# A change to a kernel

A Trainium2 kernel in raw Bass. Each change is traced through the code before it is run; then its result is given, and at the end why.

## The inputs

From the reference program:

~~~python
D_MODEL = 1024
BATCH = 1
SEQ = 512
DEPTH = 2
GLA_HEADS = 4
GLA_DK = 64
GLA_DV = 128
GLA_GATE_RANK = 16
GLA_GATE_TEMP = 16.0
GLA_CHUNK = 64
NSA_HEADS = 8
NSA_KV_GROUPS = 2
NSA_HPG = NSA_HEADS // NSA_KV_GROUPS
NSA_DH = 64
NSA_CMP_BLOCK = 32
NSA_CMP_STRIDE = 16
NSA_CMP_HIDDEN = 128
NSA_SEL_BLOCK = 64
NSA_TOPN = 16
NSA_WINDOW = 512
NSA_QBLOCK = 128
NSA_BRANCHES = 3
SGU_WIDTH = 2 * D_MODEL
SGU_GROUPS = 8
SGU_CHUNK = 128
FFN_HIDDEN = 4 * D_MODEL
NORM_EPS = 1e-6
NEG_BIG = -1e30
POS_BIG = 1e30
EVEN_PROJ_SIZES = (GLA_HEADS * GLA_DK, GLA_HEADS * GLA_DK, GLA_HEADS * GLA_DV, GLA_GATE_RANK, GLA_HEADS * GLA_DV, NSA_HEADS * NSA_DH, NSA_KV_GROUPS * NSA_DH, NSA_KV_GROUPS * NSA_DH, NSA_KV_GROUPS * NSA_DH, NSA_KV_GROUPS * NSA_DH, NSA_KV_GROUPS * NSA_DH, NSA_KV_GROUPS * NSA_DH, NSA_HEADS * NSA_BRANCHES)
EVEN_PROJ_WIDTH = sum(EVEN_PROJ_SIZES)
EVEN_MIX_WIDTH = GLA_HEADS * GLA_DV + NSA_HEADS * NSA_DH
DEPTH_2 = 1
GRID_W = 64
HEAD_DIM = 64
def setup_inputs(seed=0):
    out = dict(first_inputs(seed))
    for name, value in second_inputs(seed + 1).items():
        if name != "x":
            out[name + "_2"] = value
    return out
def setup_inputs(seed=0):
    import zlib
    import numpy as np
    out = dict(_drawn_inputs(seed))
    spreads = {}
    factors = {'nsa_gate_b': 4.689,
     'o_ln_g': 3.8,
     'o_ln_b': 22.564,
     'ln0_b_2': 2.8,
     'b_in_2': 8.0,
     'na_rpb_2': 42.814,
     'swa_sink_2': 64.0,
     'b_out_2': 3.355,
     'ln1_b_2': 2.782,
     'b_ff1_2': 6.871,
     'b_ff2_2': 3.332,
     'ln2_b_2': 2.795}
    for name, (base, spread) in spreads.items():
        noise = np.random.default_rng([zlib.crc32(name.encode()), seed]).standard_normal(out[name].shape)
        drawn = base * np.exp(spread * noise) if base else spread * noise
        out[name] = jnp.asarray(drawn.astype(out[name].dtype))
    for name, factor in factors.items():
        out[name] = (out[name] * factor).astype(out[name].dtype)
    return out
~~~

## The kernel

This version passes the check below. Parts that the changes do not touch are left out, as marked.

~~~python
from contextlib import ExitStack
import numpy as np
import concourse.bass as bass
from concourse import mybir
F32 = mybir.dt.float32
F32R = mybir.dt.float32r
BF16 = mybir.dt.bfloat16
ACT = mybir.ActivationFunctionType
ALU = mybir.AluOpType
AX = mybir.AxisListType
P = 128
T = 512
TB = T // P
D = 1024
KC = D // P
FF = 4 * D
RING = 4
AHEAD = 3
NEG = -1e30
# ... lines 20 to 29 stand in the diff
for _name, _n in STAGES:
    BASE[_name] = NP
# ... lines 32 to 38 left out
CON, NC = {}, 0
# ... lines 40 to 43 left out
ITEM, NI = {}, 0
for _name, _n in [("prep0", 8), ("gla", 4), ("nsa", 4), ("sgu", 16), ("ln0", 8), ("na", 4), ("swa", 4), ("mixed", 8), ("ln1", 8)]:
    ITEM[_name] = NI
    NI += _n
UNITS = []
# ... lines 49 to 53 left out
U_NA = len(UNITS)
# ... lines 55 to 68 left out
def panel_reader(n):
    for name, first, count in [(s, BASE[s], c) for s, c in STAGES]:
        if first <= n < first + count:
            i = n - first
            if name.startswith("ffn"):
                return "act" if i % 16 < 8 else "dve"
            if name == "sgu_in":
# ... lines 76 to 82 stand in the diff
    _r = panel_reader(_n)
    for _e in READS:
        READS[_e].append(READS[_e][-1] + (_r == _e))
# ... lines 86 to 93 stand in the diff
        sems = {}
        def sem(name):
            if name not in sems:
                sems[name] = ctx.enter_context(nc.semaphore(name))
            return sems[name]
        place = [16512]
# ... lines 100 to 107 left out
        raw = keep("raw", [P, RING, KC * P])
        ring = keep("ring", [P, RING, 2, KC * P], F32R)
# ... lines 110 to 115 stand in the diff
        vecs = keep("vecs", [P, NV])
        cons = keep("cons", [P, NC])
# ... lines 118 to 120 left out
        stat = keep("stat", [P, 16, 16])
# ... lines 122 to 124 left out
        def at(name, shape, kb, dt=F32):
            assert shared + int(kb * 1024) + int(np.prod(shape[1:])) * 4 <= nc.sbuf_usable_end, name
            return nc.alloc_sbuf_tensor_at(name, shape, dt, offset=shared + int(kb * 1024))
        xb = at("xb", [P, KC, 2, T], 0, F32R)
        acc = at("acc", [P, KC, T], 32)
# ... lines 130 to 140 left out
        g_r = at("g_r", [P, 4, T], 64)
        n_q = at("n_q", [P, 4, T], 16)
# ... lines 143 to 153 stand in the diff
        c_w2 = at("c_w2", [P, 2, HD], 78.75)
        c_pos = at("c_pos", [P, 2, CMP_BLOCK], 79.25)
        g_wg = at("g_wg", [16, 2 * P], 80)
        n_gate = at("n_gate", [P, TB, 24], 79.5)
        n_p = at("n_p", [P, 2, T], 48)
        n_pt = at("n_pt", [P, 2, T], 52)
        n_o = at("n_o", [P, TB, 8, HD], 56)
# ... lines 161 to 181 left out
        ps = [ctx.enter_context(nc.psum_tensor(f"ps{i}", [P, T], F32)) for i in range(8)]
        ident = cons[:, CON["ident"]:CON["ident"] + P]
# ... lines 184 to 189 left out
        hi_done, lo_done = sem("hi_done"), sem("lo_done")
        panel_done = sem("panel_done")
        taken = {"act": sem("act_taken"), "dve": sem("dve_taken")}
        setup = sem("setup")
        def act_split(act, n, more=0, panels_more=0):
            m = n + AHEAD
            if m >= NP:
                return
            act.wait_ge(landed[m % RING], 16 * (m // RING + 1) + more)
            if m >= RING:
                act.wait_ge(panel_done, m - RING + 1 + panels_more)
            nc.scalar.activation(ring[:, m % RING, 0], raw[:, m % RING], ACT.Copy).then_inc(hi_done, 1)
        def dve_split(dve, n, more=0):
            m = n + AHEAD
            if m >= NP:
                return
            dve.wait_ge(hi_done, m + 1 + more)
# ... lines 207 to 216 stand in the diff
                pe_free(pe, n, free_more)
            pe.wait_ge(lo_done, n + 1 + more)
            bank = ps[BANK[n]] if bank is None else bank
            blocks = list(blocks)
            for i, k in enumerate(blocks):
                if ready is not None:
                    pe.wait_ge(ready[0], ready[1] + k + 1)
                for w, xx in ((0, 0), (0, 1), (1, 0)):
                    mm = nc.tensor.matmul(bank[:, :], ring[:, n % RING, w, k * P:(k + 1) * P], operand[:, k, xx],
                                          start=(i == 0 and w == 0 and xx == 0),
                                          stop=(i == len(blocks) - 1 and w == 1))
            if last:
                mm.then_inc(panel_done, 1)
# ... lines 230 to 237 left out
            act.wait_ge(sem("xf_ready"), i + 1)
# ... lines 239 to 241 left out
            nc.gpsimd.tensor_tensor(dst[:, 1], src, dst[:, 0].bitcast(F32), ALU.subtract).then_inc(sem("xlo_ready"), 1)
        def xf_free(dve, i):
            if i >= 4:
                dve.wait_ge(sem("xlo_ready"), i - 3)
        def item_ready(name):
            return (sem("xlo_ready"), ITEM[name])
        def act_square(act, i, k, src):
            if 8 * i + k >= 2:
                act.wait_ge(sem("sq_summed"), 8 * i + k - 1)
            nc.scalar.activation(sq[:, k % 2], src, ACT.Square).then_inc(sem("sq_ready"), 1)
        def act_squares(act, i, src, wait=None):
# ... lines 253 to 257 left out
        def act_sd(act, i, eps, src=None):
# ... lines 259 to 268 left out
        def pe_square(pe, i, k):
            pe.wait_ge(sem("sq_ready"), 8 * i + k + 1)
            pe_sum(pe, sq[:, k % 2], k).then_inc(sem("sq_summed"), 1)
# ... lines 272 to 282 left out
            mm.then_inc(sem("spread"), 1)
# ... lines 284 to 287 left out
            dve.wait_ge(sem("spread"), SPREAD[name] + 1)
# ... lines 289 to 301 left out
            dve.wait_ge(sem("spread"), SPREAD[name] + 1)
# ... lines 303 to 308 left out
                    .then_inc(sem("xf_ready"), 1)
# ... lines 310 to 347 left out
        def act_items(act, name, dst, src, n=KC, first=0):
            for k in range(n):
                act_item(act, ITEM[name] + k, dst[:, first + k], src(ITEM[name] + k))
        def pool_items(pool, name, dst, src, n=KC, first=0):
# ... lines 352 to 367 left out
        def dve_ln(dve, chain, m, name, g, src=h):
# ... lines 369 to 371 left out
            dve.wait_ge(sem("spread"), SPREAD[f"mean{m}"] + 1)
# ... lines 373 to 382 left out
                                               op0=ALU.mult, op1=ALU.mult).then_inc(sem("xf_ready"), 1)
# ... lines 384 to 386 left out
                act.wait_ge(sem("xf_ready"), i + 1)
# ... lines 388 to 513 left out
                pe.wait_ge(sem("at_out"), u_)
# ... lines 515 to 530 left out
        def pe_attention(pe, first, last, probs, turned, beside=None):
            for i in range(first, last + 2):
                if i < last:
                    pe_scores(pe, i)
                if beside is not None:
                    beside(i - first)
                if first <= i - 1 < last:
                    pe_turn(pe, i - 1, probs)
                if i - 2 >= first:
                    pe_values(pe, i - 2, turned)
        NMAX, SUM, SINK, DEN, REC, WGT = range(6)
        def act_attention(act, first, last, probs, turned, beside=None):
            for i in range(first, last + 2):
                if i < last:
                    kind, g, p, t, k0, nk, head = UNITS[i]
                    s = i % 4
                    act.wait_ge(sem("at_max"), i + 1)
                    if i >= 2:
                        act.wait_ge(sem("at_turn"), i - 1)
                    src = a_s[:, i % 2, 0:nk] if kind == "na" else ps[4 + i % 2][:, 0:nk]
                    nc.scalar.activation(probs[:, i % 2, 0:nk], src, ACT.Exp, bias=stat[:, NMAX, s:s + 1],
                                         accum_out=stat[:, SUM, s:s + 1]).then_inc(sem("at_probs"), 1)
                    if kind == "swa":
                        nc.scalar.activation(stat[:, SINK, s:s + 1], col("sink", head), ACT.Exp,
                                             bias=stat[:, NMAX, s:s + 1]).then_inc(sem("at_sink"), 1)
                if first <= i - 1 < last:
                    nk = UNITS[i - 1][5]
                    act.wait_ge(sem("at_turn"), i)
                    if i >= 3:
                        act.wait_ge(sem("at_values"), i - 2)
                    nc.scalar.activation(turned[:, (i - 1) % 2, 0:nk], ps[6 + (i - 1) % 2][:, 0:nk], ACT.Copy)\
                        .then_inc(sem("at_turned"), 1)
                if beside is not None:
                    beside(i - first)
        def dve_attention(dve, chain, first, last, o, beside=None):
            for i in range(first, last + 2):
# ... lines 567 to 587 left out
                if i - 2 >= first:
                    w = i - 2
                    kind, g, p, t, k0, nk, head = UNITS[w]
                    s = w % 4
                    dve.wait_ge(sem("at_values"), w + 1)
                    den = stat[:, SUM, s:s + 1]
                    if kind == "swa":
                        dve.wait_ge(sem("at_sink"), w - U_SWA + 1)
                        chain(nc.vector.tensor_tensor(stat[:, DEN, s:s + 1], den, stat[:, SINK, s:s + 1], ALU.add))
                        den = stat[:, DEN, s:s + 1]
                    chain(nc.vector.reciprocal(stat[:, REC, s:s + 1], den))
                    res = ps[2][:, 0:HD]
                    dst = o[:, t, head]
# ... lines 601 to 608 stand in the diff
                        nc.vector.tensor_scalar(dst, res, stat[:, REC, s:s + 1], None, ALU.mult)\
                            .then_inc(sem("at_out"), 1)
                if beside is not None:
                    beside(i - first)
        def pe_outs(pe, o, count, wait):
            pe.wait_ge(*wait)
            for k in range(4):
                i = count + k
                if i >= 2:
                    pe.wait_ge(sem("xf_out"), i - 1)
                for t in range(TB):
                    mm = nc.tensor.transpose(ps[4 + i % 2][:, t * P:(t + 1) * P], o[:, t, k * P:(k + 1) * P], ident)
                mm.then_inc(sem("outs_turned"), 1)
        def dve_outs(dve, name, count, scale=None):
            for k in range(4):
                i = ITEM[name] + k
                xf_free(dve, i)
                dve.wait_ge(sem("outs_turned"), count + k + 1)
                bank = ps[4 + (count + k) % 2][:, :]
                if scale is None:
                    ins = nc.vector.tensor_copy(xf[:, i % 4], bank)
# ... lines 630 to 632 left out
                ins.then_inc(sem("xf_ready"), 1)
                dve.wait_ge(sem("xf_ready"), i + 1)
                dve.sem_inc(sem("xf_out"), 1)
# ... lines 636 to 650 left out
                pe.wait_ge(sem("v_done"), v - 1)
# ... lines 652 to 658 left out
                .then_inc(sem("v_done"), 1)
        M0, M2 = BASE["mix0_in"], BASE["mix2_in"]
        block = ctx.enter_context(nc.Block())
        @block.sync
        def _(sp):
# ... lines 664 to 669 left out
            def turn(first):
                for s in range(RING):
                    sp.wait_ge(lo_done, first + s - RING + 1)
# ... lines 673 to 676 left out
            for n in range(NP // RING * RING, NP):
                sp.wait_ge(lo_done, n - RING + 1)
                sp.dma_start(raw[:, n % RING], stream[n]).then_inc(landed[n % RING], 16)
# ... lines 680 to 683 left out
        @block.gpsimd
# ... lines 685 to 708 stand in the diff
            pool.memset(acc[:, :, :], 0.0).then_inc(sem("acc_zero"), 1)
            pool_residual(pool, 1)
            pool.wait_ge(sem("h_ready"), 2 * KC)
            pool.dma_start(gb[:, :, :], ln_gb).then_inc(sem("sgu_in"), 16)
            pool.dma_start(wst[:, :, :], w_s).then_inc(sem("wst_in"), 16)
            pool.dma_start(bs[:, :], b_s).then_inc(sem("sgu_in"), 16)
# ... lines 715 to 717 left out
            for t in range(TB):
                pool.wait_ge(sem("vn_ready"), t + 1)
                if t == 0:
                    pool.wait_ge(sem("sgu_in"), 32)
# ... lines 722 to 758 left out
        def _(pe):
# ... lines 760 to 775 left out
                pe.wait_ge(sem("v_done"), 4)
# ... lines 777 to 799 left out
                        pe.wait_ge(sem("gla_out_taken"), 2 * (t - 2) + odd + 1)
# ... lines 801 to 812 left out
            for i in range(23):
# ... lines 814 to 825 left out
                        gla_increment(c)
# ... lines 827 to 888 stand in the diff
            pe_spread(pe, "post1")
            B = BASE["sgu_in"]
# ... lines 891 to 898 left out
            pe_pair(pe, B, (sem("pre_lo"), KC), lambda k: pe_square(pe, 4, k))
# ... lines 900 to 931 left out
                             (sem("xlo_ready"), ITEM["sgu"] + KC * half) if k == 0 else None)
# ... lines 933 to 936 left out
            pe_ffn(pe, "ffn1", (sem("pre_lo"), 2 * KC), lambda k: pe_square(pe, 6, k), norm=7)
# ... lines 938 to 948 left out
            pe.wait_ge(sem("v_done"), 10)
# ... lines 950 to 965 left out
            pe_outs(pe, a_o[:, :, :, :].rearrange("p t h d -> p t (h d)"), 8, (sem("at_out"), U_SWA))
            pe.wait_ge(sem("xf_out"), 12)
            pe.wait_ge(sem("v_done"), 11)
# ... lines 969 to 973 left out
            pe_outs(pe, w_o[:, :, :, :].rearrange("p t h d -> p t (h d)"), 12, (sem("at_out"), NU))
# ... lines 975 to 994 left out
        def _(act):
# ... lines 996 to 1004 left out
            def copy_out(n, dst, func=ACT.Copy, **kw):
                act.wait_ge(panel_done, n + 1)
                return nc.scalar.activation(dst, ps[BANK[n]][:, :], func, **kw).then_inc(taken["act"], 1)
# ... lines 1008 to 1042 left out
                        .then_inc(sem("gla_out_taken"), 1)
            for i in range(23):
# ... lines 1045 to 1083 left out
                if i == 19:
                    act.wait_ge(sem("gla_ssq"), TB)
# ... lines 1086 to 1112 stand in the diff
            act_ffn(act, "ffn0", norm=3)
            act.wait_ge(sem("corrected"), 1)
# ... lines 1115 to 1118 left out
            for i in range(2 * KC):
                act_split(act, B + i)
                act.wait_ge(taken["dve"], READS["dve"][B + i + 1])
                if i >= 2:
                    act.wait_ge(sem("vt_turn"), i - 1)
                nc.scalar.activation(sq[:, i % 2], xf[:, 2 + i % 2], ACT.Gelu_apprx_tanh).then_inc(sem("v_gelu"), 1)
# ... lines 1125 to 1166 left out
            def beside(i, first, count, take):
                if i < NA_UNITS:
                    for b in blocks_beside(i, count, NA_UNITS):
                        if b % KC == 0:
                            act_split(act, first + b // KC)
                        if b % KC == KC - 1:
                            take(b // KC)
# ... lines 1174 to 1204 left out
                act.wait_ge(sem("xf_ready"), i + 1)
                nc.scalar.activation(h[:, k], tile(i), ACT.Identity, bias=col("ln2_b", k)).then_inc(sem("y_ready"), 1)
        @block.vector
        def _(dve):
# ... lines 1209 to 1257 left out
                dve.wait_ge(sem("gla_out_taken"), 2 * t + 2)
# ... lines 1259 to 1261 left out
            def gla_norm(t):
                v = g_o[:, t].rearrange("p (h d) -> p h d", h=4)
                nc.vector.tensor_tensor(v, v, stat[:, 4, 4 * t:4 * t + 4].unsqueeze(2).to_broadcast([P, 4, P]),
                                        ALU.mult).then_inc(sem("gla_o_ready"), 1)
            for i in range(23):
# ... lines 1267 to 1275 left out
                    for c in range(2 * (i - 12), min(2 * (i - 12) + 2, 2 * TB - 1)):
                        gla_step(c)
# ... lines 1278 to 1283 stand in the diff
                    for t in range(TB):
                        gla_norm(t)
# ... lines 1286 to 1350 stand in the diff
            dve.wait_ge(sem("acc_zero"), 1)
            dve_ffn(dve, "ffn0")
# ... lines 1353 to 1369 left out
                    dve.wait_ge(sem("spread"), SPREAD["pre2"] + 1)
# ... lines 1371 to 1399 left out
            dve.wait_ge(sem("sgu_in"), 32)
# ... lines 1401 to 1409 left out
                nc.vector.tensor_tensor(u[:, k], u[:, k], sq[:, k % 2], ALU.mult).then_inc(sem("xf_ready"), 1)
# ... lines 1411 to 1443 left out
            def beside(i, first, count):
                if i < NA_UNITS:
                    for b in blocks_beside(i, count, NA_UNITS):
                        if b % KC == 0:
                            dve_split(dve, first + b // KC)
# ... lines 1449 to 1481 left out
                    .then_inc(sem("xf_ready"), 1)
# ... lines 1483 to 1485 left out
            for k in range(KC):
                dve_split(dve, B + k)
                dve.wait_ge(panel_done, B + k + 1)
                nc.vector.tensor_tensor(h[:, k], h[:, k], ps[(B + k) % 4][:, :], ALU.add).then_inc(taken["dve"], 1)
            dve_ln(dve, chain, 1, "ln1", "ln1_g")
            for k in range(KC):
                dve.wait_ge(sem("ln_h"), KC + k + 1)
                ins = nc.vector.tensor_scalar(acc[:, k], h[:, k], ALPHA, col("b_ff2", k), ALU.mult, ALU.add)
            chain(ins)
            dve_ffn(dve, "ffn2")
            dve_ln(dve, chain, 2, None, "ln2_g", acc)
def packed(inputs):
    f = {k: np.asarray(v) for k, v in inputs.items()}
    def panels(w, cols=None):
# ... lines 1500 to 1505 stand in the diff
    def ffn(w1, w2):
        parts = []
        for g in range(FF // D):
            parts += [panels(w1[:, g * D:(g + 1) * D]), panels(w2[g * D:(g + 1) * D])]
        return parts
    r = np.arange
    w = f["e_w_in"][0]
    misc = np.concatenate([1024 + r(32), 2832 + r(24), 2728 + r(72)])
    even = np.concatenate([misc, r(0, 1024), r(1040, 1552), paired(1552), r(2064, 2832)])
    w2 = f["w_in_2"][0]
    two = np.concatenate([r(0, 1536), paired(1536), r(2048, 2304)])
    gates = np.concatenate([np.concatenate([2304 + c * P + r(P), 3328 + c * P + r(P)]) for c in range(KC)])
    gp = panels(w2, gates)
# ... lines 1519 to 1525 stand in the diff
        return v.reshape(-1, P).T
    gate_b = np.zeros((P, 1), np.float32)
# ... lines 1528 to 1556 left out
        for half in (0, ROPE_HALF):
            rope[hd + half:hd + half + ROPE_HALF, 0] = np.cos(ang).T
            rope[hd + half:hd + half + ROPE_HALF, 1] = np.sin(ang).T
    pos = np.tile(f["nsa_cmp_pos"][0].transpose(2, 0, 1), (2, 1, 1))
# ... lines 1561 to 1565 left out
        row, cc = divmod(p, NA_W)
# ... lines 1567 to 1590 left out
~~~

## The check

Each version is built for the chip and then run in the instruction-level simulator with its race detector on. The run must end, and the outputs must be finite and agree with the reference within bounds. A version can fail by a data race, a semaphore race, a deadlock, NaN or inf, wrong values, a read of memory that it has not written, or a refusal by the build. The simulator fills memory that was never written with NaN and refuses most reads of bytes that still belong to an earlier tile.

## Change 1, to the kernel above

~~~diff
--- before.py
+++ after.py
@@ -20,10 +20,12 @@
 HD = 64
 GLA_CHUNK = 64
 CMP_BLOCK, CMP_STRIDE, N_CMP = 32, 16, 31
+CMP_STEP = 8
+CMP_STEPS = 2 * CMP_BLOCK // CMP_STEP
 NA_W, NA_ROWS, NA_KW = 64, 8, 16
 ROPE_HALF = 8
 ALPHA = float(2.0 ** 0.25)
-STAGES = [("mix0_in", 23), ("mix0_out", 8), ("ffn0", 64), ("sgu_in", 32), ("sgu_out", 16), ("ffn1", 64),
+STAGES = [("mix0_in", 23), ("mix0_gla", 4), ("mix0_nsa", 4), ("ffn0", 64), ("sgu_in", 32), ("sgu_out", 16), ("ffn1", 64),
           ("mix2_in", 18), ("mix2_gate", 16), ("mix2_branch", 8),
           ("mix2_out", 8), ("ffn2", 64)]
 BASE, NP = {}, 0
@@ -76,7 +78,7 @@
                 return "dve"
             if name == "sgu_out":
                 return "act" if i < 8 else "dve"
-            return "dve" if name in ("mix2_branch", "mix2_out") else "act"
+            return "dve" if name in ("mix0_nsa", "mix2_branch", "mix2_out") else "act"
     raise AssertionError(n)
 READS = {"act": [0], "dve": [0]}
 for _n in range(NP):
@@ -86,8 +88,15 @@
 NA_UNITS = U_SWA - U_NA
 BESIDE = set(range(BASE["mix2_in"] + 12, BASE["mix2_branch"]))
 BANK = [n % 2 if n in BESIDE else n % 4 for n in range(NP)]
+BANKS = [{b} for b in BANK]
+for _j in range(4):
+    BANKS[BASE["mix0_gla"] + _j] = {0, 1}
+    BANKS[BASE["mix0_nsa"] + _j] = {2 * (_j % 2), 2 * (_j % 2) + 1}
 def blocks_beside(i, count, units):
     return range(i * count * KC // units, (i + 1) * count * KC // units)
+CMP_AT = {"blocks": 0, "hidden": 2, "gelu": 31, "turn": 33, "copy": 34, "kv": 35, "kv_copy": 36}
+SCORE_AT = (38, 45)
+OUT_AT = [52 + 2 * i for i in range(6)]
 NA_END = [next(i for i in range(NA_UNITS) if KC * c + KC - 1 in blocks_beside(i, 6, NA_UNITS)) for c in range(6)]
 def build(nc, stream, x, vec, con, rope, cmp_pos, cmp_w1, cmp_w2, gate_w, ln_gb, w_s, b_s, rpb, out, stop=None):
     with ExitStack() as ctx:
@@ -110,6 +119,7 @@
         xf_at = place[0]
         xf = keep("xf", [P, 4, T])
         sq = keep("sq", [P, 2, T])
+        diag_at = place[0]
         diag = keep("diag", [P, TB, P])
         rs = keep("rs", [P, T])
         misc = keep("misc", [P, T])
@@ -143,11 +153,13 @@
         n_c = at("n_c", [P, 2, T], 72)
         n_k = at("n_k", [P, 2, T], 24)
         n_v = at("n_v", [P, 2, TB, P], 28)
-        c_w1 = [at("c_w1k", [P, CMP_BLOCK, P], 32), at("c_w1v", [P, CMP_BLOCK, P], 48)]
-        c_bl = at("c_bl", [P, 2, CMP_BLOCK, 32], 64)
-        c_s = at("c_s", [P, 2, TB, 4, 32], 32)
-        c_e = at("c_e", [P, 2, TB, 4, 32], 36)
-        c_pt = at("c_pt", [P, 2, TB, P], 40)
+        c_w1 = at("c_w1", [P, 2, CMP_STEP, P], 64)
+        c_bl = nc.alloc_sbuf_tensor_at("c_bl", [P, 2, CMP_STEP, 2 * 32], F32, offset=diag_at)
+        c_hg = at("c_hg", [HD, 2, P], 81)
+        c_s = at("c_s", [P, 2, TB, 4, 32], 64)
+        c_e = at("c_e", [P, 2, TB, 4, 32], 68)
+        c_pt = at("c_pt", [P, 2, TB, P], 72)
+        c_x = at("c_x", [P, 2, 4, HD], 64)
         c_g = at("c_g", [P, 2, 2, 32], 76)
         c_kc = at("c_kc", [P, 32], 76.5)
         c_vbd = at("c_vbd", [P, 2, 4, HD], 76.75)
@@ -207,10 +219,11 @@
             nc.vector.tensor_tensor(ring[:, m % RING, 1], raw[:, m % RING], ring[:, m % RING, 0].bitcast(F32),
                                     ALU.subtract).then_inc(lo_done, 1)
         def pe_free(pe, n, more=0):
-            before = [m for m in range(max(0, n - 8), n) if BANK[m] == BANK[n]]
-            if before:
-                r = panel_reader(before[-1])
-                pe.wait_ge(taken[r], READS[r][before[-1] + 1] + more)
+            for bank in sorted(BANKS[n]):
+                before = [m for m in range(max(0, n - 8), n) if bank in BANKS[m]]
+                if before:
+                    r = panel_reader(before[-1])
+                    pe.wait_ge(taken[r], READS[r][before[-1] + 1] + more)
         def pe_panel(pe, n, operand, ready=None, more=0, free_more=0, blocks=range(KC), bank=None, free=True,
                      last=True):
             if free:
@@ -601,8 +614,13 @@
                     if kind in ("sel", "win"):
                         gate = n_gate[:, t, 3 * head + (1 if kind == "sel" else 2):3 * head + (2 if kind == "sel" else 3)]
                         chain(nc.vector.tensor_tensor(stat[:, WGT, s:s + 1], stat[:, REC, s:s + 1], gate, ALU.mult))
-                        if w >= 1:
-                            dve.wait_ge(sem("at_out"), w)
+                        if kind == "sel":
+                            nc.vector.tensor_scalar(dst, res, stat[:, WGT, s:s + 1], None, ALU.mult)\
+                                .then_inc(sem("at_out"), 1)
+                            if beside is not None:
+                                beside(i - first)
+                            continue
+                        dve.wait_ge(sem("at_out"), w)
                         nc.vector.scalar_tensor_tensor(out=dst, in0=res, scalar=stat[:, WGT, s:s + 1], in1=dst,
                                                        op0=ALU.mult, op1=ALU.add).then_inc(sem("at_out"), 1)
                     else:
@@ -685,24 +703,32 @@
         def _(pool):
             chain = Chain(pool, "pool_chain")
             pool.dma_start(g_wg[:, :], gate_w).then_inc(sem("gate_w_in"), 16)
-            pool.dma_start(c_w2[:, :, :], cmp_w2).then_inc(sem("cmp_in0"), 16)
-            pool.dma_start(c_pos[:, :, :], cmp_pos).then_inc(sem("cmp_in0"), 16)
+            pool.dma_start(c_w2[:, :, :], cmp_w2).then_inc(sem("cmp_in"), 16)
+            pool.dma_start(c_pos[:, :, :], cmp_pos).then_inc(sem("cmp_in"), 16)
             pool.memset(g_at[:, :, :, :], 0.0)
             pool.memset(g_ke[:, :, :, :, :], 0.0).then_inc(sem("gla_zero"), 1)
             pool_items(pool, "prep0", xa, tile)
+            pool.wait_ge(sem("spread"), 1)
+            pool.memset(c_bl[:, :, :, :], 0.0).then_inc(sem("cmp_zero"), 1)
+            pool.memset(c_vbd[:, :, :, :], 0.0).then_inc(sem("cmp_zero"), 1)
             pool.wait_ge(sem("gla_scores_out"), 8)
+            pool.wait_ge(sem("cmp_zero"), 2)
             for r in (0, HD):
                 v = g_at[r:r + HD, :, :, r:r + HD].rearrange("p a t i -> p (a t) i")
                 pool.affine_select(out=v, in_=v, compare_op=ALU.is_ge, fill=0.0, base=0,
                                    pattern=[[0, 4 * TB], [1, HD]], channel_multiplier=-1)\
                     .then_inc(sem("gla_masked"), 1)
-            pool.wait_ge(sem("gla_out_taken"), 2 * TB)
-            pool.dma_start(c_w1[0][:, :, :], cmp_w1[0]).then_inc(sem("cmp_in0"), 16)
-            pool.wait_ge(sem("outs_turned"), 4)
-            pool.dma_start(c_w1[1][:, :, :], cmp_w1[1]).then_inc(sem("cmp_in1"), 16)
+            pool.wait_ge(sem("xf_ready"), ITEM["gla"] + 4)
+            def load_w1(q):
+                i, first = divmod(q * CMP_STEP, CMP_BLOCK)
+                pool.dma_start(c_w1[:, q % 2], cmp_w1[i][:, first:first + CMP_STEP])\
+                    .then_inc(sem(f"cmp_w1_in{q % 2}"), 16)
+            load_w1(0)
+            load_w1(1)
             pool_items(pool, "gla", xb, tile, 4)
-            pool.memset(c_g[:, :, :, :], 0.0).then_inc(sem("cmp_zero"), 1)
-            pool.memset(c_vbd[:, :, :, :], 0.0).then_inc(sem("cmp_zero"), 1)
+            for q in range(2, CMP_STEPS):
+                pool.wait_ge(sem("cmp_hidden"), q - 1)
+                load_w1(q)
             pool_items(pool, "nsa", xb, tile, 4, 4)
             pool_residual(pool, 0)
             pool.wait_ge(sem("h_ready"), KC)
@@ -827,62 +853,115 @@
                 if i in (16, 17):
                     gla_output(2 * (i - 16))
                     gla_output(2 * (i - 16) + 1)
+                if i == 19:
+                    pe.wait_ge(sem("gla_out_taken"), 2 * TB)
+                    for t in range(TB):
+                        mm = nc.tensor.transpose(ps[4][:, t * P:(t + 1) * P], misc[:, t * P:(t + 1) * P], ident)
+                    mm.then_inc(sem("gates_turned"), 1)
+            pe.wait_ge(sem("gates_out"), 1)
             pe.wait_ge(sem("gla_out_taken"), 2 * TB)
             pe_value(pe, 20)
             pe_outs(pe, g_o, 0, (sem("gla_o_ready"), TB))
             pe_value(pe, 22)
-            pe.wait_ge(sem("xf_out"), 4)
-            for i in range(2):
-                pe.wait_ge(sem(f"cmp_in{i}"), 16 if i else 48)
-                pe.wait_ge(sem("cmp_blocks"), i + 1)
+            def gla_out_block(b):
+                n, k = BASE["mix0_gla"] + b // KC, b % KC
+                if k == 0:
+                    pe_free(pe, n)
+                    pe.wait_ge(lo_done, n + 1)
+                    if b == 0:
+                        pe.wait_ge(sem("xlo_ready"), ITEM["gla"] + 4)
+                for w, xx in ((0, 0), (0, 1), (1, 0)):
+                    mm = nc.tensor.matmul(ps[k // 4][:, :], ring[:, n % RING, w, k * P:(k + 1) * P],
+                                          xb[:, k % 4, xx], start=(k % 4 == 0 and w == 0 and xx == 0),
+                                          stop=(k % 4 == 3 and w == 1))
+                if k == KC - 1:
+                    mm.then_inc(panel_done, 1)
+            def cmp_hidden(q):
+                pe.wait_ge(sem("cmp_blocks"), q + 1)
+                pe.wait_ge(sem(f"cmp_w1_in{q % 2}"), 16 * (q // 2 + 1))
+                i, first = divmod(q * CMP_STEP, CMP_BLOCK)
+                for pos in range(CMP_STEP):
+                    mm = nc.tensor.matmul(ps[3][0:HD, i * P:(i + 1) * P], c_bl[:, q % 2, pos], c_w1[:, q % 2, pos],
+                                          start=(first + pos == 0), stop=(first + pos == CMP_BLOCK - 1))
+                mm.then_inc(sem("cmp_hidden"), 1)
+            def cmp_turn():
+                pe.wait_ge(sem("cmp_gelu"), 1)
+                for i in range(2):
+                    mm = nc.tensor.transpose(ps[3][:, i * HD:(i + 1) * HD], c_hg[:, i], ident[0:HD, 0:HD])
+                mm.then_inc(sem("cmp_turned"), 1)
+            def cmp_kv():
+                pe.wait_ge(sem("cmp_copied"), 1)
                 for g in range(2):
-                    for pos in range(CMP_BLOCK):
-                        mm = nc.tensor.matmul(ps[2 * i + g][:, 0:N_CMP], c_w1[i][HD * g:HD * g + HD, pos],
-                                              c_bl[HD * g:HD * g + HD, i, pos, 0:N_CMP], start=(pos == 0),
-                                              stop=(pos == CMP_BLOCK - 1))
-                    mm.then_inc(sem("cmp_hidden"), 1)
-            pe.wait_ge(sem("cmp_gelu"), 4)
-            for g in range(2):
-                mm = nc.tensor.matmul(ps[4][HD * g:HD * g + HD, 0:32], c_w2[:, 0], c_g[:, 0, g], start=True, stop=True)
-            mm.then_inc(sem("cmp_kv"), 1)
-            for g in range(2):
-                for j in range(4):
-                    mm = nc.tensor.matmul(ps[5][32 * j:32 * j + 32, g * HD:(g + 1) * HD], c_g[:, 1, g], c_w2[:, 1],
-                                          start=True, stop=True)
-            mm.then_inc(sem("cmp_kv"), 1)
-            pe.wait_ge(sem("cmp_kv_ready"), 2)
-            for g in range(2):
+                    mm = nc.tensor.matmul(ps[3][HD * g:HD * g + HD, 0:32], c_w2[:, 0], c_g[:, 0, g], start=True,
+                                          stop=True)
+                for g in range(2):
+                    for j in range(4):
+                        mm = nc.tensor.matmul(ps[3][32 * j:32 * j + 32, P + g * HD:P + (g + 1) * HD], c_g[:, 1, g],
+                                              c_w2[:, 1], start=True, stop=True)
+                mm.then_inc(sem("cmp_kv"), 1)
+            def cmp_score(g):
+                if g == 0:
+                    pe.wait_ge(sem("cmp_kv_ready"), 1)
+                else:
+                    pe.wait_ge(sem("cmp_probs_turned"), 1)
                 r = slice(HD * g, HD * g + HD)
                 for t in range(TB):
                     for j in range(4):
-                        mm = nc.tensor.matmul(ps[6 + g][:, (4 * t + j) * 32:(4 * t + j + 1) * 32],
+                        mm = nc.tensor.matmul(ps[3][:, (4 * t + j) * 32:(4 * t + j + 1) * 32],
                                               n_q[r, j, t * P:(t + 1) * P], c_kc[r, :], start=True, stop=True)
                 mm.then_inc(sem("cmp_scores"), 1)
-            for t in range(TB):
-                mm = nc.tensor.transpose(ps[t % 2][:, t * P:(t + 1) * P], misc[:, t * P:(t + 1) * P], ident)
-            mm.then_inc(sem("gates_turned"), 1)
-            for g in range(2):
+            def cmp_turn_probs(g):
                 pe.wait_ge(sem("cmp_probs"), g + 1)
                 for t in range(TB):
-                    mm = nc.tensor.transpose(ps[2 + g][:, t * P:(t + 1) * P],
+                    mm = nc.tensor.transpose(ps[3][:, t * P:(t + 1) * P],
                                              c_e[:, g, t].rearrange("p h c -> p (h c)"), ident)
-                mm.then_inc(sem("cmp_turn"), 1)
-            for g in range(2):
-                pe.wait_ge(sem("cmp_turned"), g + 1)
-                for t in range(TB):
-                    i = 4 * g + t
-                    if i >= 2:
-                        pe.wait_ge(sem("cmp_out_taken"), i - 1)
-                    nc.tensor.matmul(ps[4 + i % 2][:, 0:256], c_pt[:, g, t],
-                                     c_vbd[:, g].rearrange("p h d -> p (h d)"), start=True, stop=True)\
-                        .then_inc(sem("cmp_out"), 1)
-            pe.wait_ge(sem("cmp_out_taken"), 8)
-            pe_attention(pe, 0, U_NA, n_p, n_pt)
-            pe_outs(pe, n_o[:, :, :, :].rearrange("p t h d -> p t (h d)"), 4, (sem("at_out"), U_NA))
-            for k in range(KC):
-                pe_panel(pe, BASE["mix0_out"] + k, xb, item_ready("gla") if k == 0 else None)
-                if k >= 1:
-                    pe_square(pe, 1, k - 1)
+                mm.then_inc(sem("cmp_probs_turn"), 1)
+            def cmp_output(i):
+                t, g = divmod(i, 2)
+                if i == 0:
+                    pe.wait_ge(sem("cmp_probs_turned"), 2)
+                if i >= 2:
+                    pe.wait_ge(sem("cmp_out_taken"), i - 1)
+                nc.tensor.matmul(ps[3][:, 256 * g:256 * g + 256], c_pt[:, g, t],
+                                 c_vbd[:, g].rearrange("p h d -> p (h d)"), start=True, stop=True)\
+                    .then_inc(sem("cmp_out"), 1)
+            def beside_nsa(i):
+                if i % 2 == 0 and i < U_NA:
+                    gla_out_block(i // 2)
+                q, part = divmod(i - CMP_AT["hidden"], 4)
+                if part == 0 and 0 <= q < CMP_STEPS:
+                    cmp_hidden(q)
+                if i == CMP_AT["turn"]:
+                    cmp_turn()
+                if i == CMP_AT["kv"]:
+                    cmp_kv()
+                for g in range(2):
+                    if i == SCORE_AT[g]:
+                        cmp_score(g)
+                    if i == SCORE_AT[g] + 4:
+                        cmp_turn_probs(g)
+                if i in OUT_AT:
+                    cmp_output(OUT_AT.index(i))
+            pe_attention(pe, 0, U_NA, n_p, n_pt, beside_nsa)
+            cmp_output(6)
+            cmp_output(7)
+            pe_outs(pe, n_o[:, :, :, :].rearrange("p t h d -> p t (h d)"), 4, (sem("cmp_added"), 8))
+            for j in range(4):
+                n = BASE["mix0_nsa"] + j
+                pe_free(pe, n)
+                pe.wait_ge(lo_done, n + 1)
+                for k in range(KC):
+                    if j == 0 and k < 4:
+                        pe.wait_ge(sem("xlo_ready"), ITEM["nsa"] + k + 1)
+                    for w, xx in ((0, 0), (0, 1), (1, 0)):
+                        mm = nc.tensor.matmul(ps[2 * (j % 2) + k // 4][:, :], ring[:, n % RING, w, k * P:(k + 1) * P],
+                                              xb[:, 4 + k % 4, xx], start=(k % 4 == 0 and w == 0 and xx == 0),
+                                              stop=(k % 4 == 3 and w == 1))
+                mm.then_inc(panel_done, 1)
+                if j >= 1:
+                    pe_square(pe, 1, 2 * j - 2)
+                    pe_square(pe, 1, 2 * j - 1)
+            pe_square(pe, 1, KC - 2)
             pe_square(pe, 1, KC - 1)
             pe_spread(pe, "post0")
             pe_ffn(pe, "ffn0", (sem("pre_lo"), 0), lambda k: pe_square(pe, 2, k), norm=3)
@@ -1086,27 +1165,38 @@
                     nc.scalar.activation(stat[:, 1, 0:16], stat[:, 0, 0:16], ACT.Sqrt, scale=1.0 / P,
                                          bias=con_col("eps6")).then_inc(sem("gla_sd"), 1)
             act_items(act, "gla", xb, tile, 4)
-            act.wait_ge(sem("cmp_zero"), 2)
-            for i in range(2):
+            def beside_nsa(i):
+                j, part = divmod(i, 16)
+                n = BASE["mix0_gla"] + j
+                if part == 0 and j < 4:
+                    act_split(act, n)
+                if part == 15:
+                    act.wait_ge(panel_done, n + 1)
+                    nc.scalar.activation(acc[:, 2 * j], ps[0][:, :], ACT.Copy)
+                    nc.scalar.activation(acc[:, 2 * j + 1], ps[1][:, :], ACT.Copy).then_inc(taken["act"], 1)
+                if i == CMP_AT["gelu"]:
+                    act.wait_ge(sem("cmp_hidden"), CMP_STEPS)
+                    nc.scalar.activation(c_hg[:, :, :], ps[3][0:HD, 0:2 * P].rearrange("p (i d) -> p i d", i=2),
+                                         ACT.Gelu_apprx_tanh).then_inc(sem("cmp_gelu"), 1)
                 for g in range(2):
-                    act.wait_ge(sem("cmp_hidden"), 2 * i + g + 1)
-                    nc.scalar.activation(c_g[:, i, g, 0:N_CMP], ps[2 * i + g][:, 0:N_CMP], ACT.Gelu_apprx_tanh)\
-                        .then_inc(sem("cmp_gelu"), 1)
-            for g in range(2):
-                act.wait_ge(sem("cmp_centred"), g + 1)
-                nc.scalar.activation(c_e[:, g], c_s[:, g], ACT.Exp).then_inc(sem("cmp_exp"), 1)
-            for g in range(2):
-                act.wait_ge(sem("cmp_turn"), g + 1)
-                nc.scalar.activation(c_pt[:, g], ps[2 + g][:, :].rearrange("p (t q) -> p t q", t=TB), ACT.Copy)\
-                    .then_inc(sem("cmp_turned"), 1)
-            act_attention(act, 0, U_NA, n_p, n_pt)
+                    if i == SCORE_AT[g] + 2:
+                        act.wait_ge(sem("cmp_centred"), g + 1)
+                        nc.scalar.activation(c_e[:, g], c_s[:, g], ACT.Exp).then_inc(sem("cmp_exp"), 1)
+                    if i == SCORE_AT[g] + 5:
+                        act.wait_ge(sem("cmp_probs_turn"), g + 1)
+                        nc.scalar.activation(c_pt[:, g], ps[3][:, :].rearrange("p (t q) -> p t q", t=TB), ACT.Copy)\
+                            .then_inc(sem("cmp_probs_turned"), 1)
+            act_attention(act, 0, U_NA, n_p, n_pt, beside_nsa)
             act_items(act, "nsa", xb, tile, 4, 4)
-            for k in range(KC):
-                n = BASE["mix0_out"] + k
-                act_split(act, n)
-                act.wait_ge(panel_done, n + 1)
-                act_square(act, 1, k, ps[BANK[n]][:, :])
-                copy_out(n, acc[:, k])
+            def act_squares_pair(j):
+                act.wait_ge(taken["dve"], READS["dve"][BASE["mix0_nsa"] + j + 1])
+                act_square(act, 1, 2 * j, acc[:, 2 * j])
+                act_square(act, 1, 2 * j + 1, acc[:, 2 * j + 1])
+            for j in range(4):
+                act_split(act, BASE["mix0_nsa"] + j)
+                if j >= 1:
+                    act_squares_pair(j - 1)
+            act_squares_pair(3)
             act_sd(act, 1, "eps6")
             act_between(act, 0, 0, 2, 2)
             act_sd(act, 2, "eps6")
@@ -1278,6 +1368,12 @@
                 if i in (17, 18):
                     gla_squares(2 * (i - 17))
                     gla_squares(2 * (i - 17) + 1)
+                if i == 19:
+                    dve.wait_ge(sem("gates_turned"), 1)
+                    for t in range(TB):
+                        ins = nc.vector.tensor_copy(n_gate[:, t], ps[4][:, t * P + 32:t * P + 56])
+                    chain(ins)
+                    dve.sem_inc(sem("gates_out"), 1)
                 if i == 20:
                     dve.wait_ge(sem("gla_sd"), 1)
                     chain(nc.vector.reciprocal(stat[:, 4, 0:16], stat[:, 1, 0:16]))
@@ -1286,65 +1382,100 @@
             dve_value(dve, 20, n_v[:, 0])
             dve_outs(dve, "gla", 0, lambda k: (col("gla_norm", k), g_r[:, k]))
             dve_value(dve, 22, n_v[:, 1])
-            dve.wait_ge(sem("cmp_in0"), 48)
-            for i in range(2):
+            def cmp_blocks(q):
+                if q == 0:
+                    dve.wait_ge(sem("cmp_zero"), 2)
+                    dve.wait_ge(sem("cmp_in"), 32)
+                    dve.wait_ge(taken["act"], READS["act"][M0 + 23])
+                if q >= 2:
+                    dve.wait_ge(sem("cmp_hidden"), q - 1)
+                i, first = divmod(q * CMP_STEP, CMP_BLOCK)
+                half, at_s = divmod(first, CMP_STRIDE)
                 src = n_c[:, i].rearrange("p (c s) -> p s c", s=CMP_STRIDE)
-                for half in range(2):
-                    sl = slice(CMP_STRIDE * half, CMP_STRIDE * half + CMP_STRIDE)
-                    ins = nc.vector.tensor_tensor(c_bl[:, i, sl, 0:N_CMP], src[:, :, half:half + N_CMP],
-                                                  c_pos[:, i, sl].unsqueeze(2).to_broadcast([P, CMP_STRIDE, N_CMP]),
-                                                  ALU.add)
+                for g in range(2):
+                    r = slice(HD * g, HD * g + HD)
+                    ins = nc.vector.tensor_tensor(c_bl[r, q % 2, :, 32 * g:32 * g + N_CMP],
+                                                  src[r, at_s:at_s + CMP_STEP, half:half + N_CMP],
+                                                  c_pos[r, i, first:first + CMP_STEP].unsqueeze(2)
+                                                  .to_broadcast([HD, CMP_STEP, N_CMP]), ALU.add)
                 ins.then_inc(sem("cmp_blocks"), 1)
-            dve.wait_ge(sem("cmp_kv"), 1)
-            nc.vector.tensor_copy(c_kc[:, :], ps[4][:, 0:32]).then_inc(sem("cmp_kv_ready"), 1)
-            dve.wait_ge(sem("cmp_kv"), 2)
-            for j in range(4):
-                r = slice(32 * j, 32 * j + 32)
-                ins = nc.vector.tensor_copy(c_vbd[r, :, j], ps[5][r, 0:2 * HD].rearrange("p (g d) -> p g d", g=2))
-            ins.then_inc(sem("cmp_kv_ready"), 1)
-            for g in range(2):
+            def cmp_copy():
+                dve.wait_ge(sem("cmp_turned"), 1)
+                nc.vector.tensor_copy(c_g[:, :, :, :].rearrange("p i g c -> p (i g c)"), ps[3][:, 0:2 * HD])\
+                    .then_inc(sem("cmp_copied"), 1)
+            def cmp_kv_copy():
+                dve.wait_ge(sem("cmp_kv"), 1)
+                nc.vector.tensor_copy(c_kc[:, :], ps[3][:, 0:32])
+                for j in range(4):
+                    r = slice(32 * j, 32 * j + 32)
+                    ins = nc.vector.tensor_copy(c_vbd[r, :, j], ps[3][r, P:2 * P].rearrange("p (g d) -> p g d", g=2))
+                ins.then_inc(sem("cmp_kv_ready"), 1)
+            def cmp_centre(g):
                 dve.wait_ge(sem("cmp_scores"), g + 1)
                 for t in range(TB):
                     neg = cons[:, CON["cmpneg"] + 32 * t:CON["cmpneg"] + 32 * t + 32].unsqueeze(1)
-                    ins = nc.vector.tensor_tensor(c_s[:, g, t], ps[6 + g][:, t * P:(t + 1) * P]
+                    ins = nc.vector.tensor_tensor(c_s[:, g, t], ps[3][:, t * P:(t + 1) * P]
                                                   .rearrange("p (h c) -> p h c", h=4), neg.to_broadcast([P, 4, 32]),
                                                   ALU.add)
                 chain(ins)
                 flat = c_s[:, g].rearrange("p t h c -> p (t h) c")
-                chain(nc.vector.tensor_reduce(stat[:, g, 0:16], flat, AX.X, ALU.max))
-                nc.vector.tensor_tensor(flat, flat, stat[:, g, 0:16].unsqueeze(2).to_broadcast([P, 16, 32]),
+                chain(nc.vector.tensor_reduce(stat[:, 7, 0:16], flat, AX.X, ALU.max))
+                nc.vector.tensor_tensor(flat, flat, stat[:, 7, 0:16].unsqueeze(2).to_broadcast([P, 16, 32]),
                                         ALU.subtract).then_inc(sem("cmp_centred"), 1)
-            dve.wait_ge(sem("gates_turned"), 1)
-            for t in range(TB):
-                ins = nc.vector.tensor_copy(n_gate[:, t], ps[t % 2][:, t * P + 32:t * P + 56])
-            chain(ins)
-            for g in range(2):
+            def cmp_normalise(g):
                 dve.wait_ge(sem("cmp_exp"), g + 1)
                 for t in range(TB):
                     one = cons[:, CON["cmpone"] + 32 * t:CON["cmpone"] + 32 * t + 32].unsqueeze(1)
                     ins = nc.vector.tensor_tensor(c_e[:, g, t], c_e[:, g, t], one.to_broadcast([P, 4, 32]), ALU.mult)
                 chain(ins)
                 flat = c_e[:, g].rearrange("p t h c -> p (t h) c")
-                chain(nc.vector.tensor_reduce(stat[:, 2 + g, 0:16], flat, AX.X, ALU.add))
-                chain(nc.vector.tensor_scalar(stat[:, 4 + g, 0:16], stat[:, 2 + g, 0:16], 1e-30, None, ALU.max))
-                chain(nc.vector.reciprocal(stat[:, 6 + g, 0:16] if g == 0 else stat[:, 9, 0:16],
-                                           stat[:, 4 + g, 0:16]))
-                rec = stat[:, 6, 0:16] if g == 0 else stat[:, 9, 0:16]
+                den, kept, rec = (stat[:, row, 0:16] for row in (7, 9, 10))
+                chain(nc.vector.tensor_reduce(den, flat, AX.X, ALU.add))
+                chain(nc.vector.tensor_scalar(kept, den, 1e-30, None, ALU.max))
+                chain(nc.vector.reciprocal(rec, kept))
                 nc.vector.tensor_tensor(flat, flat, rec.unsqueeze(2).to_broadcast([P, 16, 32]), ALU.mult)\
                     .then_inc(sem("cmp_probs"), 1)
-            for g in range(2):
-                for t in range(TB):
-                    i = 4 * g + t
-                    dve.wait_ge(sem("cmp_out"), i + 1)
-                    gate = n_gate[:, t, 12 * g:12 * g + 12:3].unsqueeze(2).to_broadcast([P, 4, HD])
-                    nc.vector.tensor_tensor(n_o[:, t, 4 * g:4 * g + 4],
-                                            ps[4 + i % 2][:, 0:256].rearrange("p (h d) -> p h d", h=4), gate,
-                                            ALU.mult).then_inc(sem("cmp_out_taken"), 1)
-            dve.wait_ge(sem("cmp_out_taken"), 8)
-            dve_attention(dve, chain, 0, U_NA, n_o)
+            def cmp_add(i):
+                t, g = divmod(i, 2)
+                dve.wait_ge(sem("cmp_out"), i + 1)
+                dve.wait_ge(sem("at_out"), 16 * (t + 1))
+                if i >= 2:
+                    dve.wait_ge(sem("cmp_added"), i - 1)
+                gate = n_gate[:, t, 12 * g:12 * g + 12:3].unsqueeze(2).to_broadcast([P, 4, HD])
+                nc.vector.tensor_tensor(c_x[:, g], ps[3][:, 256 * g:256 * g + 256].rearrange("p (h d) -> p h d", h=4),
+                                        gate, ALU.mult).then_inc(sem("cmp_out_taken"), 1)
+                dve.wait_ge(sem("cmp_out_taken"), i + 1)
+                dst = n_o[:, t, 4 * g:4 * g + 4]
+                nc.vector.tensor_tensor(dst, dst, c_x[:, g], ALU.add).then_inc(sem("cmp_added"), 1)
+            def beside_nsa(i):
+                j, part = divmod(i, 16)
+                if part == 0 and j < 4:
+                    dve_split(dve, BASE["mix0_gla"] + j)
+                q, part = divmod(i - CMP_AT["blocks"], 4)
+                if part == 0 and 0 <= q < CMP_STEPS:
+                    cmp_blocks(q)
+                if i == CMP_AT["copy"]:
+                    cmp_copy()
+                if i == CMP_AT["kv_copy"]:
+                    cmp_kv_copy()
+                for g in range(2):
+                    if i == SCORE_AT[g] + 1:
+                        cmp_centre(g)
+                    if i == SCORE_AT[g] + 3:
+                        cmp_normalise(g)
+                if i - 1 in OUT_AT:
+                    cmp_add(OUT_AT.index(i - 1))
+            dve_attention(dve, chain, 0, U_NA, n_o, beside_nsa)
+            cmp_add(6)
+            cmp_add(7)
             dve_outs(dve, "nsa", 4)
-            for k in range(KC):
-                dve_split(dve, BASE["mix0_out"] + k)
+            for j in range(4):
+                n = BASE["mix0_nsa"] + j
+                dve_split(dve, n)
+                dve.wait_ge(panel_done, n + 1)
+                for k in (2 * j, 2 * j + 1):
+                    ins = nc.vector.tensor_tensor(acc[:, k], acc[:, k], ps[2 * (j % 2) + k % 2][:, :], ALU.add)
+                ins.then_inc(taken["dve"], 1)
             dve_rms(dve, chain, 1, "post0")
             dve_between(dve, 1, 0, 2)
             dve_deferred(dve, chain, 2)
@@ -1500,6 +1631,8 @@
         w = w if cols is None else w[:, cols]
         n = w.shape[1] // P
         return w.reshape(KC, P, n, P).transpose(2, 1, 0, 3).reshape(n, P, KC * P)
+    def halves(w):
+        return w.reshape(4, P, 4, 2, P).transpose(2, 1, 3, 0, 4).reshape(4, P, KC * P)
     def paired(first):
         hd = np.arange(8 * HD).reshape(2, 4, HD).transpose(1, 0, 2).reshape(-1)
         return first + hd
@@ -1519,7 +1652,7 @@
     branch = panels(np.concatenate([f["w_branch_na_2"][0], f["w_branch_swa_2"][0]], 0))
     ow = f["o_w_out"][0]
     stream = np.concatenate(
-        [panels(w, even), panels(f["e_w_out"][0]), *ffn(f["ffn_w1"][0], f["ffn_w2"][0]), panels(f["o_w_in"][0], np.concatenate([2 * D + r(2 * D), r(2 * D)])),
+        [panels(w, even), halves(f["e_w_out"][0][:512]), halves(f["e_w_out"][0][512:]), *ffn(f["ffn_w1"][0], f["ffn_w2"][0]), panels(f["o_w_in"][0], np.concatenate([2 * D + r(2 * D), r(2 * D)])),
          panels(ow[:D]), panels(ow[D:]), *ffn(f["ffn_w1"][1], f["ffn_w2"][1]), panels(w2, two), gp, branch,
          panels(f["w_out_2"][0]), *ffn(f["w_ff1_2"][0], f["w_ff2_2"][0])])
     def cols(v):
~~~

### Trace

1. Hunks in order.
- Constants: `CMP_STEP` 8, `CMP_STEPS` 8. `mix0_out` becomes `mix0_gla` (panels 23-26, reader act) and `mix0_nsa` (27-30, reader dve).
- `BANKS` gives gla panels {0,1} and nsa panels {0,1} or {2,3}; schedule tables are added.
- `c_bl` goes to `diag_at`; `c_w1`, `c_s`, `c_e`, `c_pt`, `c_x`, `c_hg` are placed.
- `pe_free` loops over banks.
- `sel` units write `n_o` plainly.
- Pool: early memsets, `c_w1` streamed in eighths.
- PE: gates turned at i==19 in ps[4]; compression in ps[3] beside attention; output panels by halves.
- ACT and DVE: matching `beside_nsa`, half sums in `acc`.
- Packing: `halves`.

2. Space. `c_bl` is 2·8·64·4 = 4096 bytes from `diag_at`; `diag` is 2048 and `rs` the next 2048, so it covers both exactly. Is `rs` still read when Pool clears it? The memset follows `pool_items(pool, "prep0", ...)` and `spread` 1, and the prep0 items come out of DVE's `xf_ready` products. The body of `pool_items` is left out. `c_w1` (8192 bytes at 64) lies on `g_r`, whose last reads are the gla `dve_outs`; `pool.wait_ge(sem("xf_ready"), ITEM["gla"] + 4)` covers them. `c_hg` occupies 81-82, after `g_wg` at 80-81.

3. Streaming. Trip q=0: DVE blocks at i=0, PE at i=2. Trip q=2: `load_w1(2)` waits `cmp_hidden` 1, so slot 0 is free; PE waits `cmp_w1_in0` 32. Trip q=7: load waits 6, PE waits `cmp_w1_in1` 64 at i=30. Each slot has its own semaphore and at most one load in flight, so no early partial count meets a wait. `c_bl` off-diagonal halves and columns 31 and 63 stay zero from the memset, so the unused `c_g` column is gelu(0)=0, written in full by `cmp_copy`. Shapes are legal: stationary [128,64], moving [128,128], output [64,128]. This part holds.

4. Output panels. `halves` puts input block k%4 and output half k//4 at column block k, matching `ps[k // 4]` and `xb[:, k % 4]`. Panel 23 occupies PE at i=0..14; ACT copies at i=15; panel 24 at i=16 waits `taken["act"]`. Last: panel 26, i=48..62, copied at 63. DVE adds into `acc` after `panel_done` 28 upward; PE for panel 27 waited the ACT copies of panel 26 through `pe_free`, so the `acc` writes precede. Splits: ACT at i=16 waits `panel_done` 24, met at PE i=14. No cycle appears.

5. Removed `pe.wait_ge(sem("xf_out"), 4)`. Does `pe_scores(0)` overwrite ps[4] while `dve_outs` still reads it? `pe_value(pe, 22)` stands between, and `dve_value(dve, 22, ...)` follows `dve_outs` on DVE. Whether `pe_value` waits for a DVE copy made there is in left-out lines. That stays open. `n_v` is safe for `pe_values(0)` at i=2, since `cmp_hidden(0)` waits `cmp_blocks` 1, which comes after `dve_value`.

6. The ps[3] chain. Hidden groups finish, ACT gelu at 31 waits count 8, turn at 33 waits `cmp_gelu`, copy at 34, kv at 35 waits `cmp_copied`, kv copy at 36, scores(0) at 38 wait `cmp_kv_ready`. Then centre 39, exp 40, normalise 41, turn 42 (ps[3] rewritten only after `cmp_probs`, hence after centring), ACT copy 43, scores(1) at 45 wait `cmp_probs_turned` 1, and so on to ACT 50. Every handover of the bank up to here is a full one. `c_s`, `c_e` and stat rows 7, 9, 10 follow the same chain.

7. The last users of ps[3]. `nc.tensor.matmul(ps[3][:, 256 * g:256 * g + 256], ...)` alternates halves of one 2 KiB bank, on all 128 partitions. The waits are `if i == 0: pe.wait_ge(sem("cmp_probs_turned"), 2)` and `if i >= 2: pe.wait_ge(sem("cmp_out_taken"), i - 1)`. Output 0 is at PE trip 52, output 1 at PE trip 54. DVE's `cmp_add(0)` reads `ps[3][:, 0:256]` in trip 53 after `cmp_out` 1. Output 1 has no `cmp_out_taken` wait at all.

Does something else order it after that read? In trip 54 `beside` runs before `pe_turn(53)` and `pe_values(52)`. The preceding turn is unit 52, in trip 53, needing its probabilities and therefore `at_max` 53, which DVE makes in or before trip 52 or 53 ahead of its `beside`. The preceding `pe_values(51)` needs earlier `at_out` counts, at most 51, again before DVE's `beside(53)`. `pe_scores(54)` reuses a score bank of unit 52; its lines are left out, but such a reuse needs only that unit's readers. No printed wait puts `cmp_add(0)`'s read before output 1.

8. The same test on later trips. Output 2 (PE trip 56) waits `cmp_out_taken` 1, so only read 0 is done; read 1 of columns 256:512, at DVE trip 55, is not covered. Outputs 6 and 7 follow each other after the loop: output 7 waits count 6, which covers reads 0-5, while read 6 needs `cmp_out` 7, `at_out` 64 and `cmp_added` 5. So PE writes columns 256:512 of ps[3] with DVE free to read 0:256 of ps[3]. The waits protect the columns, not the bank. The removed code used `ps[4 + i % 2]`, two banks, for which the wait of two back was enough.

The Trainium skill's PSUM page says that a TensorE write and a VectorE read in one bank and quadrant collide even at disjoint columns, that hardware does not arbitrate, and that semaphores must guard by bank and quadrant. All four quadrants coincide here.

9. Remaining places. `cmp_add` waits `at_out` 16(t+1), which suits units ordered by t with 16 each; `UNITS` is left out. Its `c_x` slot is freed by `cmp_added` i-1. `c_x` over `c_s` comes after the last exp. The `sel` branch calls `beside` before `continue`, so nothing is skipped.

10. Weighing. The first fault on the printed lines is the unordered sharing of bank 3 between `cmp_output(i)` and `cmp_add(i-1)`, first for i=1. The left-out waits of `pe_scores`, and whether an order of bank reuse there happens to close trip 54, leave some doubt, but outputs 6 and 7 are back to back with no scores between. The open item of step 5 would also be a data race. The forecast is a PSUM bank conflict.

Verdict before the run: it fails with a data race (chance of passing: 27 in 100).

### Result

The version failed with a data race.

~~~text
PsumBankConflict: PSUM bank conflict (core 0): PE WRITE(ps4) and the earlier DVE READ(ps4) both use PSUM bank 4, partitions 0-31, and nothing orders them: the earlier instruction is DVE instruction #114 and engine PE is only synchronized with DVE instructions through #113.
Prior Instruction I-13579 : DVE TensorScalarPtr wait:S[outs_turned]>=3 out=[dt.float32@xf_53_set+1024:[[2048, 128], [1, 512]]] in=[dt.float32@ps4_set:[[512, 128], [1, 512]], dt.float32@vecs_58_set+68:[[209, 128], [1, 1]], dt.float32@g_r_79_set+1024:[[2048, 128], [1, 512]]] op0=AluOpType.mult reverse0=False op1=AluOpType.mult reverse1=False apply_transpose=False is_tensor_scalar_addr=False is_scalar_tensor_tensor=True is_tensor_tensor_scan=False negate_second_output=False  update:S[xf_ready]++1
Current Instruction I-1305 :  PE Matmult out=[dt.float32@ps4_set:[[512, 128], [1, 128]]] in=[dt.float32@n_k_82_set:[[1024, 64], [1, 128]], dt.float32@n_q_80_set:[[2048, 64], [1, 128]]] start_tensor_calc=True stop_tensor_calc=False tile_size=(64, 128) tile_position=(0, 0) 
~~~

## Trying a fix

Step 5's open question is this fault: DVE #114, `outs_turned` >= 3, is gla `dve_outs` k=2 reading `ps4`; PE, synchronized through #113, writes it in `pe_scores(0)`. The removed `xf_out` wait returns. Steps 7 and 8's `ps[3]` slip is mended in `cmp_output`.

~~~diff
--- before.py
+++ after.py
@@ -864,4 +864,5 @@
             pe_outs(pe, g_o, 0, (sem("gla_o_ready"), TB))
             pe_value(pe, 22)
+            pe.wait_ge(sem("xf_out"), 4)
             def gla_out_block(b):
                 n, k = BASE["mix0_gla"] + b // KC, b % KC
@@ -921,6 +922,6 @@
                 if i == 0:
                     pe.wait_ge(sem("cmp_probs_turned"), 2)
-                if i >= 2:
-                    pe.wait_ge(sem("cmp_out_taken"), i - 1)
+                if i >= 1:
+                    pe.wait_ge(sem("cmp_out_taken"), i)
                 nc.tensor.matmul(ps[3][:, 256 * g:256 * g + 256], c_pt[:, g, t],
                                  c_vbd[:, g].rearrange("p h d -> p (h d)"), start=True, stop=True)\
~~~

`xf_out` 4 orders all four gla reads of ps[4] and ps[5] before the first scores; DVE reaches it without attention. Each `cmp_output(i)` now follows read i-1: output 1 in PE trip 54 needs DVE trip 53, which needs only PE trip 53, so no cycle arises. Output 7 waits for `cmp_add(6)`, whose inputs are already issued. Faults in early memory reuse, resting on left-out lines, are the remaining risk. Chance of passing: 77 in 100.

The patched version passed the check.

The pass bears out the restored `xf_out` wait as a cure; the patched version was not run on a chip. The `cmp_output` hunk was never tested alone, so the run does not prove it. The restored wait asks for one read more than bank 4 needs: score 0 also waits for the bank 5 read. The forecast's "needs only PE trip 53" rests partly on left-out lines of `dve_attention`, and naming `pe_scores(0)` rests on its left-out body.

## Why change 1 failed

The rule, from the message and the Trainium skill's PSUM page, is that a TensorE write and a VectorE read in one bank and quadrant must be ordered. `pe_outs` waits two reads back, so its last two, k=2 in bank 4 and k=3 in bank 5, stay unordered for the first scores. Only k=2 shares the bank that score 0 writes; before score 1, `gla_out_block(0)` waits `xlo_ready` for all four gla items, which come after the k=3 read. The deleted wait covered both, since `dve_outs` increments `xf_out` after each read completes. The page reports an error and wrong data on overlap, so a chip can go wrong too.

The trace in hindsight. The right outcome was forecast for the wrong reason: steps 7 and 8 carried the verdict with bank 3, while the message names bank 4. Step 5 asked about exactly the reported pair but left it "open", resting on the left-out lines of `pe_value`; the result settles it as a race. Step 10 is false: "The first fault on the printed lines is the unordered sharing of bank 3". The first is the deleted `xf_out` wait, met at the opening scores, long before trip 52.

The bank 3 fault recounts correctly (output 7 waits `cmp_out_taken` 6, read 6 makes it 7), but the failing run stopped before reaching it. In the patched version each output from 1 on waits for the read just before it.

To carry over. When a rewrite deletes a wait between two users of the same PSUM banks, count how many reads the remaining waits cover; a producer that waits two back leaves its last two reads unordered for the next writer of their banks, unless another wait covers them.
